# A change to a kernel

A Trainium2 kernel in raw Bass. Each change is traced through the code before it is run; then its result is given, and at the end why.

## The inputs

From the reference program:

~~~python
D_MODEL = 2048
BATCH = 1
SEQ = 128
DEPTH = 1
DEC_BATCH = 1
DEC_SEQ = 512
PAST_LEN = 256
GRID_W = 64
N_HEADS = 16
N_KV_HEADS = 4
HEAD_DIM = 128
Q_GROUP = N_HEADS // N_KV_HEADS
ATTN_WIDTH = N_HEADS * HEAD_DIM
KV_WIDTH = N_KV_HEADS * HEAD_DIM
WINDOW = 128
BLOCK = 128
CONV_WIDTH = D_MODEL // 2
CONV_KERNEL = 31
N_EXPERTS = 16
D_EXPERT = D_MODEL // 2
EC_FACTOR = 2
ROPE_BASE = 10000.0
EPS = 1e-6
N_MOD = 6
NEG = -1e30
SPLITS = (2 * CONV_WIDTH,
          2 * CONV_WIDTH + ATTN_WIDTH,
          2 * CONV_WIDTH + ATTN_WIDTH + KV_WIDTH,
          2 * CONV_WIDTH + ATTN_WIDTH + 2 * KV_WIDTH,
          2 * CONV_WIDTH + ATTN_WIDTH + 2 * KV_WIDTH + D_MODEL)
IN_COLS = 2 * CONV_WIDTH + ATTN_WIDTH + 2 * KV_WIDTH + 2 * D_MODEL
kernel_name = "hybrid_diffusion_conformer_swa_ec_step"
_drawn_inputs = setup_inputs
def setup_inputs(seed: int = 0) -> dict:
    key = jax.random.key(seed)
    ks = jax.random.split(key, 32)
    f32 = jnp.float32
    nrm = lambda k, shp, s: jax.random.normal(k, shp, f32) * s
    D = D_MODEL
    return {
        "x_prompt": nrm(ks[0], (BATCH, SEQ, D), 1.0),
        "x_sample": nrm(ks[1], (DEC_BATCH, DEC_SEQ, D), 1.0),
        "c": nrm(ks[2], (DEC_BATCH, D), 1.0),
        "cache_k": nrm(ks[3], (DEC_BATCH, DEPTH, PAST_LEN, N_KV_HEADS, HEAD_DIM), 1.0),
        "cache_v": nrm(ks[4], (DEC_BATCH, DEPTH, PAST_LEN, N_KV_HEADS, HEAD_DIM), 1.0),
        "c_ctx": nrm(ks[5], (D,), 1.0),
        "w_ada": nrm(ks[6], (DEPTH, D, N_MOD * D), 0.5 * D ** -0.5),
        "b_ada": nrm(ks[7], (DEPTH, N_MOD * D), 0.01),
        "norm1_g": 1.0 + nrm(ks[8], (DEPTH, D), 0.01),
        "w_in": nrm(ks[9], (DEPTH, D, IN_COLS), D ** -0.5),
        "conv_dw": nrm(ks[10], (DEPTH, CONV_KERNEL, CONV_WIDTH), CONV_KERNEL ** -0.5),
        "conv_dw_b": nrm(ks[11], (DEPTH, CONV_WIDTH), 0.01),
        "conv_ln_g": 1.0 + nrm(ks[12], (DEPTH, CONV_WIDTH), 0.01),
        "conv_ln_b": nrm(ks[13], (DEPTH, CONV_WIDTH), 0.01),
        "w_conv_out": nrm(ks[14], (DEPTH, CONV_WIDTH, D), CONV_WIDTH ** -0.5),
        "attn_sink": nrm(ks[15], (DEPTH, N_HEADS), 0.5),
        "w_attn_out": nrm(ks[16], (DEPTH, ATTN_WIDTH, D), ATTN_WIDTH ** -0.5),
        "w_out": nrm(ks[17], (DEPTH, D, D), D ** -0.5),
        "norm2_g": 1.0 + nrm(ks[18], (DEPTH, D), 0.01),
        "w_router": nrm(ks[19], (DEPTH, D, N_EXPERTS), D ** -0.5),
        "b_router": nrm(ks[20], (DEPTH, N_EXPERTS), 0.01),
        "w_exp_gate": nrm(ks[21], (DEPTH, N_EXPERTS, D, D_EXPERT), D ** -0.5),
        "w_exp_up": nrm(ks[22], (DEPTH, N_EXPERTS, D, D_EXPERT), D ** -0.5),
        "w_exp_down": nrm(ks[23], (DEPTH, N_EXPERTS, D_EXPERT, D), D_EXPERT ** -0.5),
        "final_norm_g": 1.0 + nrm(ks[24], (D,), 0.01),
    }
def setup_inputs(seed=0):
    import zlib
    import numpy as np
    out = dict(_drawn_inputs(seed))
    spreads = {}
    factors = {'cache_k': 6.151,
     'cache_v': 5.115,
     'b_ada': 4.327,
     'norm1_g': 5.971,
     'conv_dw_b': 8.0,
     'conv_ln_g': 8.0,
     'conv_ln_b': 8.0,
     'attn_sink': 8.0,
     'norm2_g': 8.0,
     'b_router': 8.0,
     'final_norm_g': 5.661}
    for name, (base, spread) in spreads.items():
        noise = np.random.default_rng([zlib.crc32(name.encode()), seed]).standard_normal(out[name].shape)
        drawn = base * np.exp(spread * noise) if base else spread * noise
        out[name] = __import__('jax').numpy.asarray(drawn.astype(out[name].dtype))
    for name, factor in factors.items():
        out[name] = (out[name] * factor).astype(out[name].dtype)
    return out
~~~

## The kernel

This version passes the check below. Parts that the changes do not touch are left out, as marked.

~~~python
import concourse.bass as bass
from concourse import mybir
from concourse.alu_op_type import AluOpType as ALU
F32 = mybir.dt.float32
F32R = mybir.dt.float32r
U32 = mybir.dt.uint32
ACT = mybir.ActivationFunctionType
AX = mybir.AxisListType.X
ds = bass.ds
D = 2048
KT = D // 128
NL = 512
NC = 128
N = NL + NC
PAST = 256
NH, NKV, HD = 16, 4, 128
GROUP = NH // NKV
CW = D // 2
CT = CW // 128
TAPS = 31
PAD = TAPS // 2
NE = 16
FT = (D // 2) // 128
CAPL, CAPC = 2 * NL // NE, 2 * NC // NE
CAP = CAPL + CAPC
EPS = 1e-6
SCALE = HD ** -0.5
NEG = -1e30
HALF = N // 2
ZW = PAD + NL + 2 * PAD + NC + PAD
CO = ZW - 2 * PAD
UNIT = 2048
RAW, SPL = 4, 2
A1, QN, GN, SN, TN, CN, ON = 2 * KT, 24, 16, 32, 16, 8, 16
ADA = 6 * KT
U = 4
US = 8
G_Q = A1
G_G = G_Q + QN
G_S = G_G + GN
G_T = G_S + 3 * SN
G_C = G_T + TN
G_O = G_C + CN
G_E = G_O + ON
CREDIT = SPL
CONDW = 62
SLOTS = CAP
PIECES = 2 * KT + 2 * FT
EU = PIECES // 2
ERING = 12
LEAD = ERING - 2
AHEAD = 3
ROW = D + 16
TURNS = 6
def ada_use(j):
    return raw_use(j if j < 2 else j + 2, 0, 1, 0, 0)
def ada_of(j):
    return j // 2 + (KT if j % 2 else 0)
def raw_use(first, stride, body, i, k):
    at = first + stride * k
    return at % RAW, at // RAW + i * (body * stride // RAW)
def build(nc, a, out):
    def sem(name):
        return nc.alloc_semaphore(name)
# ... lines 65 to 68 left out
    Y0 = S0 + 2 * SPL * UNIT * 4
    Z0 = 229344
    names = {}
    def at(name, shape, dtype, offset):
        offset = (offset + 31) // 32 * 32
        names[name] = nc.alloc_sbuf_tensor_at(name, shape, dtype, offset=offset)
        size = 4
        for x in shape[1:]:
            size *= x
        assert offset + size <= Z0, (name, offset + size)
        return names[name], offset + size
# ... lines 80 to 85 left out
    SMALL = o
# ... lines 87 to 96 left out
    ident, o = at("ident", [128, 128], F32, o)
    ones, o = at("ones", [128, 128], F32, o)
# ... lines 99 to 152 left out
    xres, o = at("xres", [128, 3, N], F32, o)
    sq, o = at("sq", [128, N], F32, o)
    ssum, o = at("ssum", [128, N], F32, o)
    xst, o = at("xst", [128, 2, 5, 128], F32, o)
    zst, o = at("zst", [128, 2, 5, 128], F32, o)
    cprod, _ = at("cprod", [128, 2, NE, KT], F32, o - N * 4)
    wrg, o = at("wrg", [128, 2, KT, NE], F32, o)
    wr, o = at("wr", [128, KT, NE], F32, o)
    assert o <= ON0, (o, ON0)
    shslot, o = at("shslot", [SLOTS, D], F32, ON0)
    g2slot, o = at("g2slot", [SLOTS, D], F32, o)
    cst, o = at("cst", [128, 5, NE], F32, o)
    brow, o = at("brow", [128, NE], F32, o)
    csum, o = at("csum", [128, 2, NE], F32, o)
    rstat, o = at("rstat", [128, 4, 5], F32, o)
    assert o <= SMALL - 512, (o, SMALL)
    stage, o = at("stage", [128, 3, 2, KT], F32, ON0 + 6 * N * 4)
    rowsb, o = at("rowsb", [96, 128], F32, o)
    assert o <= ON0 + 2 * D * 4
    lg5, o = at("lg5", [128, 5, NE], F32, Y0)
    sm5b, o = at("sm5b", [128, 5], F32, o)
    rs16, o = at("rs16", [128, 5, 16], F32, o)
    work, o = at("work", [16, N], F32, o)
    vals, o = at("vals", [16, SLOTS], F32, o)
    idxu, o = at("idxu", [16, SLOTS], U32, o)
    idxf, o = at("idxf", [16, SLOTS], F32, o)
    gate_all, o = at("gate_all", [SLOTS, NE], F32, o)
    idx_all, o = at("idx_all", [SLOTS, NE], U32, o)
    xe, o = at("xe", [SLOTS, ROW], F32, o)
# ... lines 182 to 197 left out
    pu = nc.alloc_psum_tensor("pu", [128, 4, 512], F32)
    ps = nc.alloc_psum_tensor("ps", [128, 2, 512], F32)
    pt = nc.alloc_psum_tensor("pt", [128, 2, 512], F32)
    def dr(name, shape):
        return nc.dram_tensor(name, shape, F32).ap()
# ... lines 203 to 220 left out
    const_made, fold_made = sem("const_made"), sem("fold_made")
    cond_ready = sem("cond_ready")
    sq_made, sq_summed = sem("sq_made"), sem("sq_summed")
    norm_mm, norm_t, norm_sq = sem("norm_mm"), sem("norm_t"), sem("norm_sqrt")
    vec_done = sem("vec_done")
    xn_ready = sem("xn_ready")
    h_hi, h_lo = sem("h_hi"), sem("h_lo")
    tabs_loaded = sem("tabs_loaded")
    rope_b, rope_swapped, rope_out, rope_stored = sem("rope_b"), sem("rope_swapped"), sem("rope_out"), sem("rope_stored")
    rope_a = sem("rope_a")
    v_read, v_tr, v_tok, v_stored, vx_stored = sem("v_read"), sem("v_tr"), sem("v_tok"), sem("v_stored"), sem("vx_stored")
    glu_sig, glu_z = sem("glu_sig"), sem("glu_z")
    z_zero = sem("z_zero")
    values_loaded = sem("values_loaded")
    kv_loaded, q_loaded = sem("kv_loaded"), [sem("q_loaded0"), sem("q_loaded1")]
    att_qk, att_nm, att_exp, att_pn = sem("att_qk"), sem("att_nm"), sem("att_exp"), sem("att_pn")
    att_tr, att_pt, att_pv, att_out = sem("att_tr"), sem("att_pt"), sem("att_pv"), sem("att_out")
    att_v = sem("att_v")
    att_stored = [sem("att_stored0"), sem("att_stored1")]
# ... lines 240 to 247 left out
    mix_sum, mix_hi, mix_lo = sem("mix_sum"), sem("mix_hi"), sem("mix_lo")
    x_res = [sem(f"x_res{i}") for i in range(3)]
    res_done, res_sq, res_sum = sem("res_done"), sem("res_sq"), sem("res_sum")
    stage_made, rows_turned, rows_out = sem("stage_made"), sem("rows_turned"), sem("rows_out")
    rows_stored, gscrow_loaded, slots_loaded = sem("rows_stored"), sem("gscrow_loaded"), sem("slots_loaded")
    rt_loaded, wrg_made, cst_sum, cst_mm = sem("rt_loaded"), sem("wrg_made"), sem("cst_sum"), sem("cst_mm")
    post_tr, post_mm, x_turned, z_turned = sem("post_tr"), sem("post_mm"), sem("x_turned"), sem("z_turned")
    acc_stored, z_stored = [sem("acc_stored0"), sem("acc_stored1")], [sem("z_stored0"), sem("z_stored1")]
    sq_mm, rstd_stored = sem("sq_mm"), sem("rstd_stored")
    rt_pe, rt_vec, rt_act = sem("rt_pe"), sem("rt_vec"), sem("rt_act")
    unit_loaded = [sem(f"unit_loaded{i}") for i in range(ERING)]
    ex_hi, ex_lo, ex_mm = sem("ex_hi"), sem("ex_lo"), sem("ex_mm")
    xe_loaded, xe_made = sem("xe_loaded"), sem("xe_made")
    psu_mm, psu_hi, psu_lo = sem("psu_mm"), sem("psu_hi"), sem("psu_lo")
    hid_silu, hid_done = sem("hid_silu"), sem("hid_done")
    y_made, y_free, y_added = sem("y_made"), sem("y_free"), sem("y_added")
    fin_sq, fin_c, fin_root, fin_scaled = sem("fin_sq"), sem("fin_c"), sem("fin_root"), sem("fin_scaled")
    fin_tr, fin_vec, fin_act, fin_stored = sem("fin_tr"), sem("fin_vec"), sem("fin_act"), sem("fin_stored")
    pool_passed, vec_passed = sem("pool_passed"), sem("vec_passed")
    SEGS = [(0, 0, 0, HALF), (HALF, 1, 0, NL - HALF), (NL, 1, NL - HALF, HALF)]
    def att_steps():
        return [(h, j) for h in range(GROUP) for j in range(NL // 128 + 1)]
    STEPS = att_steps()
    NS = len(STEPS)
    CUT = [min(3 * k, NS) for k in range(US + 1)]
    ON_MM = CREDIT + QN + GN + SN + TN + 2 * CN
    def keys_of(j):
        lo, hi = max(0, j - 1), min(NL // 128, j + 2)
        return lo, hi
    def sync_program(sp):
        def load(src, slot, use, first=False):
            if not first:
                sp.wait_ge(raw_freed[slot], 2 * use)
            sp.dma_start(raw[:, slot, :], src).then_inc(raw_loaded[slot], 16)
# ... lines 282 to 305 left out
        def expert_unit(e, j):
            sp.dma_start(ering[:, (j + LEAD) % ERING, :],
                         a["w_experts"][e * EU + j]).then_inc(unit_loaded[(j + LEAD) % ERING], 16)
        for j in range(EU):
            if j < ERING - LEAD:
                sp.wait_ge(raw_freed[j], 2 * (G_E // RAW))
            if j == ERING - LEAD:
                sp.wait_ge(dense_mm, ON_MM + ON)
            if j >= ERING:
                sp.wait_ge(ex_lo, j - ERING + 1)
# ... lines 316 to 324 left out
        for q in range(5):
            for h in range(2):
                sp.wait_ge(fin_vec, 2 * q + h + 1)
                sp.wait_ge(fin_act, 2 * q + h + 1)
                sp.dma_start(out["y"][8 * h:8 * h + 8, :, 128 * q:128 * q + 128].rearrange("k p n -> p k n"),
                             fout[:, q, 8 * h:8 * h + 8, :]).then_inc(fin_stored, 16)
        sp.wait_ge(fin_stored, 16 * 10)
    def pool_program(pool):
        def settle():
            pool.sem_inc(pool_passed, 1)
        pool.memset(ident[:, :], 0.0).then_inc(const_made, 1)
        pool.memset(ones[:, :], 1.0 / D).then_inc(const_made, 1)
        pool.memset(condw[:, :, :], 0.0).then_inc(const_made, 1)
        pool.wait_ge(const_made, 3)
        pool.affine_select(out=ident[:, :], in_=ident[:, :], compare_op=ALU.not_equal, fill=1.0, base=0,
                           pattern=[[-1, 128]], channel_multiplier=1).then_inc(const_made, 1)
        for dst, name in ((bada, "b_ada"), (norms, "norms"), (taps, "taps"), (convp, "convp"),
                          (sinks, "sinks")):
            pool.dma_start(dst[:], a[name]).then_inc(small_loaded, 16)
# ... lines 344 to 347 left out
        def store_v(n):
            pool.wait_ge(v_read, n + 1)
            pool.dma_start(out["v"][n], vst[:, NL:N]).then_inc(vx_stored, 16)
            pool.wait_ge(v_tok, n + 1)
            pool.dma_start(v_d[n], vtk[:, :].rearrange("p (t d) -> p t d", d=HD)).then_inc(v_stored, 16)
        def rotate(n, dst, state=None):
            pool.wait_ge(rope_b, n + 1)
            settle()
            for q in range(4):
                s = q ^ 1
                pool.dma_start(rbs[32 * q:32 * q + 32, :], rb[32 * s:32 * s + 32, :]).then_inc(rope_swapped, 16)
            pool.wait_ge(rope_out, n + 1 + 1)
            settle()
            pool.dma_start(dst, ro[:, :]).then_inc(rope_stored, 16)
            if state is not None:
                pool.dma_start(state, ro[:, NL:N]).then_inc(rope_stored, 16)
# ... lines 364 to 369 left out
        def load_group(i):
            pool.wait_ge(rope_stored, 16 * (2 * NKV + NH))
            pool.wait_ge(v_stored, 16 * NKV)
            load_q(i, 0)
            pool.wait_ge(att_qk, NS * i + 10)
            settle()
            pool.dma_start(ktg[:, 0:N], kT_d[i]).then_inc(kv_loaded, 16)
            pool.dma_start(ktg[:, N:N + PAST], a["cache_k"][i]).then_inc(kv_loaded, 16)
            pool.wait_ge(att_pv, NS * i + 1)
            settle()
            pool.dma_start(vg[:, 0:5, :], v_d[i]).then_inc(values_loaded, 16)
            pool.dma_start(vg[:, 5:7, :], a["cache_v"][i]).then_inc(values_loaded, 16)
        def load_q(i, h):
            pool.wait_ge(att_qk, NS * i + 5 * h + 5)
            settle()
            pool.dma_start(qh[:, h % 2, :], qT_d[i * GROUP + h]).then_inc(q_loaded[h % 2], 16)
# ... lines 386 to 408 left out
        def gate_load(m, which):
            pool.dma_start(gl[:, m % 2, :], th_d[which * KT + m]).then_inc(gl_loaded[m % 2], 16)
# ... lines 411 to 434 left out
        def load_x(t):
            pool.dma_start(xres[:, t % 3, :], a["x"][:, t, :]).then_inc(x_res[t % 3], 16)
        pool.wait_ge(dense_mm, ON_MM)
        for t in range(3):
# ... lines 439 to 450 left out
        for t in range(ON):
            cols = slice(128 * t, 128 * t + 128)
            if t + 3 < ON:
                pool.wait_ge(post_mm, t + 1)
                pool.wait_ge(res_sq, t + 1)
                load_x(t + 3)
# ... lines 457 to 462 left out
        def gather(e):
            pool.indirect_dma_start(xe[:, :], None, z_d[:, :],
                                    bass.IndirectOffsetOnAxis(ap=idx_all[:, e:e + 1], axis=0)).then_inc(xe_loaded, 16)
        def scatter(e):
            pool.indirect_dma_start(acc_d[:, :], bass.IndirectOffsetOnAxis(ap=idx_all[:, e:e + 1], axis=0), ysl[:, :],
                                    None, compute_op=ALU.add).then_inc(y_added, 16)
        for b in range(2):
            pool.wait_ge(z_stored[b], 16 * (ON // 2))
            pool.wait_ge(acc_stored[b], 16 * (ON // 2))
        pool.wait_ge(rstd_stored, 16)
        pool.wait_ge(rt_vec, RV_END)
# ... lines 474 to 485 left out
    RV_RSTD = 7
    RV_LOGITS = 11
    RV_AFF = 14
    RV_TOP = RV_AFF + 3 * (CAPL // 8) - 1 + 3 * (CAPC // 8) - 1 + 2
    RV_END = RV_TOP + 2
    def tensor_program(pe):
        def ada_unit(slot, use, u, bank, read=None):
            pe.wait_ge(raw_loaded[slot], 16 * (use + 1))
            if read is not None:
                pe.wait_ge(mod_ready, read)
            for kt in range(KT):
                g = 32 * (kt % 4)
                last = nc.tensor.matmul(bank[g:g + 32, 0:128], condw[:, kt, 30 - 2 * u:62 - 2 * u],
                                        raw[:, slot, kt * 128:kt * 128 + 128], start=u == 0 and kt < 4,
                                        stop=kt >= KT - 4, skip_group_check=True)
            last.then_inc(raw_freed[slot], 2)
        def row_out(bank, row, read, n):
            pe.wait_ge(ada_read, read)
            nc.tensor.matmul(bank[:, 128:128 + 2 * n], row, fold[:, 0:2 * n], start=True,
                             stop=True).then_inc(ada_turned, 1)
        def dense(d, p, dk, pk, hi, lo, k0, k1, off, kts):
            for kt in range(k0, k1):
                w = off + kt * 128
                for c in range(2):
                    o = pu[:, 2 * pk + c, 0:HALF]
                    cols = slice(c * HALF, c * HALF + HALF)
                    nc.tensor.matmul(o, whi[:, dk, w:w + 128], hi[:, kt, cols], start=kt == 0, stop=False)
                    nc.tensor.matmul(o, whi[:, dk, w:w + 128], lo[:, kt, cols], start=False, stop=False)
                    last = nc.tensor.matmul(o, wlo[:, dk, w:w + 128], hi[:, kt, cols], start=False,
                                            stop=kt == kts - 1)
            if k1 == kts:
                last.then_inc(dense_mm, 1)
        def dense_start(d, p, i=0, body=0):
            pe.wait_ge(hi_ready, d + 1)
            pe.wait_ge(lo_ready, d + 1)
            pe.wait_ge(psum_free[p % 2], i * (body // 2) + (p // 2 + 1))
        def mean_over_channels(src, dst, width, signal):
            for c in range(2):
                last = nc.tensor.matmul(dst[:, c, 0:width], ones[:, :], src[:, c * width:(c + 1) * width],
                                        start=True, stop=True)
            last.then_inc(signal, 1)
# ... lines 527 to 535 left out
        def first_units(kt):
            for d in range(2):
                if kt == 0:
                    dense_start(d, d)
                pe.wait_ge(h_hi, kt + 1)
                pe.wait_ge(h_lo, kt + 1)
                dense(d, d, d, d, hhi, hlo, kt, kt + 1, 0, KT)
# ... lines 543 to 571 left out
        def qk(i, n):
# ... lines 573 to 583 left out
            else:
                nc.tensor.matmul(ps[:, 0, 0:NC], qb, ktg[:, NL:N], start=True, stop=True).then_inc(att_qk, 1)
        def qk_past(i, n):
            h, j = STEPS[n]
            if j < NL // 128:
                pe.wait_ge(att_pt, i * NS + n + 1)
                nc.tensor.matmul(ps[:, 1, 0:PAST], qh[:, h % 2, 128 * j:128 * j + 128], ktg[:, N:N + PAST], start=True,
                                 stop=True).then_inc(att_qk, 1)
        def turn(i, n):
            h, j = STEPS[n]
            lo, hi = keys_of(j)
            blocks = hi - lo + 2 if j < 4 else 1
            pe.wait_ge(att_pn, i * NS + (n + 1))
            pe.wait_ge(att_out, i * NS + n + 1)
            for b in range(blocks):
                last = nc.tensor.transpose(pt[:, 0, 128 * b:128 * b + 128] if b < 4 else ps[:, 1, 0:128],
                                           pn[:, 128 * b:128 * b + 128], ident[:, :])
            last.then_inc(att_tr, 1)
        def pv(i, n):
            h, j = STEPS[n]
            lo, hi = keys_of(j)
            vs = [*range(lo, hi), 5, 6] if j < 4 else [4]
            if n == 0:
                pe.wait_ge(values_loaded, i * 32 + 32)
            pe.wait_ge(att_pt, i * NS + (n + 1) + 1)
            for b, v in enumerate(vs):
                last = nc.tensor.matmul(pt[:, 0, 0:128], vg[:, v, :], pt_sb[:, 128 * b:128 * b + 128],
                                        start=b == 0, stop=b == len(vs) - 1)
            last.then_inc(att_pv, 1)
# ... lines 613 to 618 left out
                def part(k0, k1):
                    dense(d, d, k % 2, k % 2, hhi, hlo, k0, k1, 0, KT)
# ... lines 621 to 647 left out
        D_T = QN + GN + SN
# ... lines 649 to 664 left out
        nc.tensor.transpose(ps[0:96, 0, 0:128], stage[:, :, :, :].rearrange("p r s k -> p (r s k)"),
                            ident[:, :]).then_inc(rows_turned, 1)
        pe.wait_ge(ln_hi, CT)
        pe.wait_ge(ln_lo, CT)
# ... lines 669 to 675 left out
        def post(t):
            pe.wait_ge(res_done, t + 1)
            if t:
                pe.wait_ge(x_turned, t)
                pe.wait_ge(z_turned, t)
            for q in range(5):
                last = nc.tensor.transpose(ps[:, q // 4, 128 * (q % 4):128 * (q % 4) + 128],
                                           xres[:, t % 3, 128 * q:128 * q + 128], ident[:, :])
            last.then_inc(post_tr, 1)
            if t == 0:
                pe.wait_ge(cst_sum, 1)
                nc.tensor.matmul(pt[:, 0, 0:2 * NE], ones[:, :], csum[:, :, :].rearrange("p s e -> p (s e)"),
                                 start=True, stop=True).then_inc(cst_mm, 1)
                pe.wait_ge(wrg_made, 1)
            for q in range(5):
                last = nc.tensor.matmul(pt[:, 1, NE * q:NE * q + NE], xres[:, t % 3, 128 * q:128 * q + 128],
                                        wrg[:, q // 4, t, :], start=t == 0 and q == 0, stop=t == ON - 1,
                                        skip_group_check=True)
            last.then_inc(post_mm, 1)
        for t in range(ON):
            d, p = D_T + TN + CN + t, D_T + TN + 2 * CN + t
            dense_start(d, p)
            dense(d, p, t % 2, t % 2, hhi, hlo, 0, KT, 0, KT)
            if t:
                post(t - 1)
        post(ON - 1)
        pe.wait_ge(res_sum, ON)
        for q in range(5):
            last = nc.tensor.matmul(pt[:, 1, 5 * NE + q:5 * NE + q + 1], ssum[:, 128 * q:128 * q + 128], ones[:, 0:1],
                                    start=False, stop=True, skip_group_check=True)
        last.then_inc(sq_mm, 1)
        pe.wait_ge(x_turned, ON)
        pe.wait_ge(z_turned, ON)
        pe.wait_ge(rt_vec, RV_AFF)
        for q in range(5):
            last = nc.tensor.transpose(ps[0:16, q // 4, 128 * (q % 4):128 * (q % 4) + 128], lg5[:, q, :], ident[:, :])
        last.then_inc(rt_pe, 1)
        pe.wait_ge(rt_vec, RV_TOP)
        nc.tensor.transpose(pt[0:SLOTS, 0, 0:NE], vals[:, :], ident[0:16, 0:16])
        nc.tensor.transpose(pt[0:SLOTS, 0, NE:2 * NE], idxf[:, :], ident[0:16, 0:16]).then_inc(rt_pe, 1)
        def slots_turn(g, made, turn, bank):
            pe.wait_ge(xe_made, made)
            pe.wait_ge(psu_lo, turn + 1)
            for k in range(4):
                c = 128 * (4 * g + k)
                last = nc.tensor.transpose(ps[:, bank, SLOTS * k:SLOTS * k + SLOTS], xe[:, c:c + 128],
                                           ident[0:SLOTS, 0:SLOTS])
            last.then_inc(psu_mm, 1)
        def hid_turn(made, turn, bank):
            pe.wait_ge(hid_done, made)
            pe.wait_ge(psu_lo, turn + 1)
            for k in range(4):
                last = nc.tensor.transpose(ps[:, bank, SLOTS * k:SLOTS * k + SLOTS], hid[:, 128 * k:128 * k + 128],
                                           ident[0:SLOTS, 0:SLOTS])
            last.then_inc(psu_mm, 1)
# ... lines 731 to 771 left out
    def scalar_program(act):
        def split_hi(slot, use, d, dk):
            act.wait_ge(raw_loaded[slot], 16 * (use + 1))
            act.wait_ge(dense_mm, d_done(d))
            nc.scalar.copy(whi[:, dk, :], raw[:, slot, :]).then_inc(hi_ready, 1)
            act.wait_ge(hi_ready, d + 1)
            act.sem_inc(raw_freed[slot], 1)
        def ada_read_out(slot, use, bank, row):
            act.wait_ge(raw_freed[slot], 2 * use + 2)
            nc.scalar.copy(row, bank[:, 0:128]).then_inc(ada_read, 1)
        for freed in (att_exp, att_pt, att_out):
            act.sem_inc(freed, 1)
# ... lines 784 to 792 left out
        def modulated_hi(kt):
            act.wait_ge(xn_ready, kt + 1)
            nc.scalar.copy(hhi[:, kt, :], xin[:, kt, :]).then_inc(h_hi, 1)
        rows = (row0, row1)
        for j in range(A1):
# ... lines 798 to 807 left out
        def ahead(i, k, body, first, stride, d0, count, nxt):
            if isinstance(i, int) and i * body + k + 2 >= count:
                if nxt is None:
                    return None
                m = i * body + k + 2 - count
                return (*raw_use(nxt, 1, U, 0, m), d0 + count + m)
            return (*raw_use(first, stride, body, i, k + 2), i * body + (d0 + k + 2))
        scalar_program.ahead = ahead
        for d in range(2 * NKV):
            if d < NKV:
# ... lines 818 to 821 left out
                nc.scalar.copy(vst[:, :].rearrange("p (c n) -> p c n", c=2),
                               pu[:, 2 * (d % 2):2 * (d % 2) + 2, 0:HALF]).then_inc(v_read, 1)
                act.wait_ge(v_read, d + 1)
                act.sem_inc(psum_free[d % 2], 1)
            if 1 <= d <= NKV:
                n = d - 1
                act.wait_ge(v_tr, n + 1)
                if n:
                    act.wait_ge(v_stored, 16 * n)
                nc.scalar.copy(vtk[:, 0:640], pt[:, :, :].rearrange("p b n -> p (b n)")[:, 0:640]).then_inc(v_tok, 1)
            split_hi(*raw_use(G_Q, 1, U, 0, d + 2), d + 2, d % 2)
        with act.Fori(2 * NKV // U, QN // U) as i:
# ... lines 834 to 836 left out
        def glu(i, k):
            n = i * U + k
            if k % 2 == 0:
                act.wait_ge(dense_mm, n + (QN + 1 + CREDIT))
                act.wait_ge(glu_z, i * (U // 2) + k // 2 + 1)
                nc.scalar.activation(gsig[:, :].rearrange("p (c n) -> p c n", c=2),
                                     pu[:, 2 * (k % 2):2 * (k % 2) + 2, 0:HALF], ACT.Sigmoid).then_inc(glu_sig, 1)
                act.wait_ge(glu_sig, i * (U // 2) + k // 2 + 1)
                act.sem_inc(psum_free[0], 1)
# ... lines 846 to 872 left out
        def turned(i, n):
            h, j = STEPS[n]
            lo, hi = keys_of(j)
            w = 128 * (hi - lo + 2) if j < 4 else 128
            act.wait_ge(att_tr, i * NS + (n + 1) + 1)
            last = nc.scalar.copy(pt_sb[:, 0:min(w, 512)], pt[:, 0, 0:min(w, 512)])
            if w > 512:
                last = nc.scalar.copy(pt_sb[:, 512:w], ps[:, 1, 0:w - 512])
            last.then_inc(att_pt, 1)
        def head_out(i, n):
            act.wait_ge(att_pv, i * NS + (n + 2))
            if n >= 2:
                act.wait_ge(att_stored[n % 2], (i * (NS // 2) + n // 2) * 16)
            nc.scalar.copy(ao[:, n % 2, :], pt[:, 0, 0:128]).then_inc(att_out, 1)
        def stage_s(i):
            def next_unit(k):
                slot, use, d2 = ahead(i, k, US, G_S, 3, QN + GN, SN, G_T)
                split_hi(slot, use, d2, k % 2)
# ... lines 891 to 923 left out
        D_T = QN + GN + SN
        act.wait_ge(dense_mm, D_T + CREDIT)
        for m in range(KT):
            act.wait_ge(attn_loaded[m // 2 % 4], 16 * (m // 8 + 1))
            nc.scalar.copy(hhi[:, m, :], att8[:, m % 8, :]).then_inc(attn_hi, 1)
        def ln_squares():
            for m in range(CT):
                act.wait_ge(ln_c, 1 + m + 1)
                if m >= 2:
                    act.wait_ge(ln_sum2, m - 1)
                nc.scalar.activation(lq[:, m % 2, 0:CO], zt[:, m, 0:CO], ACT.Square).then_inc(ln_sq, 1)
        def ln_root():
            act.wait_ge(ln_c, LN_R)
            nc.scalar.activation(ls2[:, 0:CO], ls3[:, 0:CO], ACT.Sqrt).then_inc(norm_sq, 1)
        def ln_swish():
            act.wait_ge(ln_c, LN_RSTD)
            for m in range(CT):
# ... lines 941 to 949 left out
                if m == 0:
                    act.wait_ge(ln_c, LN_RSTD + CT)
                nc.scalar.copy(ahi[:, m, :], row[:, 0:N]).then_inc(ln_hi, 1)
        def finish_split(t, base_d, first, n_next, n):
            if t + 2 < n:
                split_hi(*raw_use(first, 1, U, 0, t + 2), base_d + t + 2, t % 2)
            elif n_next is not None:
                split_hi(*raw_use(n_next, 1, U, 0, t + 2 - n), base_d + t + 2, t % 2)
# ... lines 958 to 966 left out
        for m in range(KT):
            act.wait_ge(mix_sum, m + 1)
            nc.scalar.copy(hhi[:, m, :], (lt2 if m % 2 else lt1)[:, 0:N]).then_inc(mix_hi, 1)
            if m % 2:
                c = m // 2
                finish_split(c, D_T + TN, G_C, G_O, CN)
        flat = ps[:, :, :].rearrange("p b n -> p (b n)")[:, 0:N].rearrange("p (t c) -> p t c", c=128)
        def tokens_out(t):
            act.wait_ge(post_tr, t + 1)
            if t >= 2:
                act.wait_ge(acc_stored[t % 2], 16 * (t // 2))
            nc.scalar.copy(xst[:, t % 2, :, :], flat).then_inc(x_turned, 1)
        for t in range(ON):
            if t:
                tokens_out(t - 1)
            act.wait_ge(res_done, t + 1)
            if t:
                act.wait_ge(res_sum, t)
            nc.scalar.activation(sq[:, :], xres[:, t % 3, :], ACT.Square).then_inc(res_sq, 1)
            finish_split(t, D_T + TN + CN, G_O, None, ON)
        tokens_out(ON - 1)
        act.wait_ge(rt_vec, 2)
        nc.scalar.activation(rstat[:, 0, :], rstat[:, 1, :], ACT.Sqrt).then_inc(rt_act, 1)
        act.wait_ge(rt_vec, RV_LOGITS)
        nc.scalar.activation(lg5[:, :, :], lg5[:, :, :], ACT.Exp).then_inc(rt_act, 1)
        def unit_hi(e, j):
            slot = (j + LEAD) % ERING
            act.wait_ge(unit_loaded[slot], 32 * e + 16 * (j // ERING + 1))
            nc.scalar.copy(ehi[:, j % AHEAD, :], ering[:, slot, :]).then_inc(ex_hi, 1)
        def turned_hi(dst, turn, bank):
            act.wait_ge(psu_mm, turn + 1)
            nc.scalar.copy(dst, ps[:, bank, 0:4 * SLOTS].rearrange("p (k s) -> p k s", k=4)).then_inc(psu_hi, 1)
        def silu(e, h):
            act.wait_ge(ex_mm, e * EU + 8 * (h + 1))
            nc.scalar.activation(hid[:, :], pu[0:SLOTS, 2 * h, :], ACT.Silu).then_inc(hid_silu, 1)
        act.wait_ge(dense_mm, ON_MM + ON)
        for j in range(AHEAD):
            unit_hi(0, j)
# ... lines 1005 to 1036 left out
    def d_done(d):
        D_C = QN + GN + SN + TN
        if isinstance(d, int):
            prev = d - SPL
            if prev < D_C:
                return prev + 1 + CREDIT
            if prev < D_C + CN:
                return D_C + 2 * (prev - D_C + 1) + CREDIT
            return prev + CN + 1 + CREDIT
        return d + (1 + CREDIT - SPL)
    LN_R = 1 + CT + 2
    LN_RSTD = LN_R + 4
    ln_sum2 = sem("ln_sum2")
    def vector_program(vec):
        chain = [0]
        def link(ins):
            chain[0] += 1
            ins.then_inc(vec_done, 1)
            vec.wait_ge(vec_done, chain[0])
        def split_lo(slot, use, d, dk):
            vec.wait_ge(hi_ready, d + 1)
            nc.vector.tensor_tensor(wlo[:, dk, :], raw[:, slot, :], whi[:, dk, :].bitcast(F32),
                                    ALU.subtract).then_inc(lo_ready, 1)
            vec.wait_ge(lo_ready, d + 1)
            vec.sem_inc(raw_freed[slot], 1)
# ... lines 1062 to 1070 left out
        def add_bias(turned, rows, bank, n):
            vec.wait_ge(ada_turned, turned)
            nc.vector.tensor_tensor(mod[:, rows, :], bank[:, 128:128 + 2 * n].rearrange("p (a c) -> p a c", c=2),
                                    bada[:, rows].unsqueeze(2).to_broadcast([128, n, 2]), ALU.add).then_inc(mod_ready, 1)
# ... lines 1075 to 1094 left out
        for kt in range(KT):
            link(nc.vector.tensor_tensor(xin[:, kt, :], xin[:, kt, :], rstd[:, :], ALU.mult))
            add_bias(kt + 1, slice(kt, kt + KT + 1, KT), pt[:, kt % 2, :], 2)
            vec.wait_ge(mod_ready, kt + 1)
            link(nc.vector.scalar_tensor_tensor(out=gsc[:, kt, :], in0=mod[:, KT + kt, :], scalar=1.0,
# ... lines 1100 to 1103 left out
                                    ALU.mult, ALU.add).then_inc(xn_ready, 1)
            vec.wait_ge(h_hi, kt + 1)
            nc.vector.tensor_tensor(hlo[:, kt, :], xin[:, kt, :], hhi[:, kt, :].bitcast(F32),
                                    ALU.subtract).then_inc(h_lo, 1)
        def rotate(i, d, k, n):
            vec.wait_ge(dense_mm, d + (1 + CREDIT))
            src = pu[:, 2 * (k % 2):2 * (k % 2) + 2, 0:HALF]
            vec.wait_ge(rope_out, n + 1)
            nc.vector.tensor_tensor(ra[:, :].rearrange(c2, c=2), src, cost[:, :].rearrange(c2, c=2),
                                    ALU.mult).then_inc(rope_a, 1)
            nc.vector.tensor_tensor(rb[:, :].rearrange(c2, c=2), src, sint[:, :].rearrange(c2, c=2),
                                    ALU.mult).then_inc(rope_b, 1)
            vec.wait_ge(rope_b, n + 1)
            vec.sem_inc(psum_free[k % 2], 1)
            vec.wait_ge(rope_swapped, n * 64 + 64)
            if i is None:
                stored = 32 * n
            else:
                stored = n * 16 + 16 * NKV
# ... lines 1123 to 1163 left out
        def maxima(i, n):
            h, j = STEPS[n]
            lo, hi = keys_of(j)
            w = 128 * (hi - lo)
            s = i * NS + n
            vec.wait_ge(att_qk, s + 11)
            v = i * (4 * NS) + 4 * n
            if j < 4:
                nc.vector.reduce_max(mx[:, 0:1], ps[:, 1, 0:PAST], AX).then_inc(att_v, 1)
                vec.wait_ge(att_v, v + 1)
                vec.sem_inc(vec_passed, 1)
                m0 = 128 if j == 0 else 0
                nc.vector.tensor_tensor_reduce(out=sm[:, 0:w], in0=ps[:, 0, 0:w], in1=mask[:, m0:m0 + w], scale=1.0,
                                               scalar=mx[:, 0:1], op0=ALU.add, op1=ALU.max,
                                               accum_out=mx[:, 1:2]).then_inc(att_v, 1)
            else:
                nc.vector.reduce_max(mx[:, 1:2], ps[:, 0, 0:NC], AX).then_inc(att_v, 2)
            vec.wait_ge(att_v, v + 2)
            nc.vector.tensor_scalar(nm[:, 0:1], mx[:, 1:2], -SCALE, negsink[:, ds(i * GROUP + h, 1)], ALU.mult,
                                    ALU.min).then_inc(att_nm, 1)
        def normalise(i, n):
            h, j = STEPS[n]
            lo, hi = keys_of(j)
            w = 128 * (hi - lo) + PAST if j < 4 else NC
            v = i * (4 * NS) + 4 * n
            vec.wait_ge(att_exp, i * NS + (n + 1) + 1)
            nc.vector.reduce_sum(rd[:, 0:1], dn[:, 0:3 if j < 4 else 2], AX).then_inc(att_v, 1)
            vec.wait_ge(att_v, v + 3)
            nc.vector.reciprocal(rd[:, 1:2], rd[:, 0:1]).then_inc(att_v, 1)
            vec.wait_ge(att_v, v + 4)
            vec.wait_ge(att_tr, i * NS + n + 1)
            nc.vector.tensor_scalar(pn[:, 0:w], pe_[:, 0:w], rd[:, 1:2], None, ALU.mult).then_inc(att_pn, 1)
# ... lines 1196 to 1216 left out
            def next_unit(k):
                slot, use, d2 = ahead(i, k, US, G_S, 3, QN + GN, SN, G_T)
                split_lo(slot, use, d2, k % 2)
# ... lines 1220 to 1236 left out
        D_T = QN + GN + SN
# ... lines 1238 to 1248 left out
        def finish_split(t, base_d, first, n_next, n):
            if t + 2 < n:
                split_lo(*raw_use(first, 1, U, 0, t + 2), base_d + t + 2, t % 2)
            elif n_next is not None:
                split_lo(*raw_use(n_next, 1, U, 0, t + 2 - n), base_d + t + 2, t % 2)
        lnc = [0]
        def ln(ins):
            lnc[0] += 1
            ins.then_inc(ln_c, 1)
        def ln_link(ins):
            ln(ins)
            vec.wait_ge(ln_c, lnc[0])
        def ln_mean():
            vec.wait_ge(conv_done, TAPS * CT + 1)
            nc.vector.tensor_reduce(ls1[:, 0:CO], zt[:, :, 0:CO].rearrange("p m c -> p c m"), AX,
                                    ALU.add).then_inc(ln_sum, 1)
# ... lines 1265 to 1293 left out
        def ln_low():
            for m in range(CT):
                vec.wait_ge(ln_hi, m + 1)
                row = lt2 if m % 2 else lt1
                nc.vector.tensor_tensor(alo[:, m, :], row[:, 0:N], ahi[:, m, :].bitcast(F32),
                                        ALU.subtract).then_inc(ln_lo, 1)
# ... lines 1300 to 1343 left out
        def tokens_z(t):
            vec.wait_ge(x_turned, t + 1)
            if t == 0:
                vec.wait_ge(gscrow_loaded, 16)
            if t >= 2:
                vec.wait_ge(z_stored[t % 2], 16 * (t // 2))
            cols = slice(128 * t, 128 * t + 128)
            nc.vector.tensor_tensor(zst[:, t % 2, 0:4, :], ps[:, 0, :].rearrange("p (t c) -> p t c", c=128),
                                    gscrow[:, 0, cols].unsqueeze(1).to_broadcast([128, 4, 128]), ALU.mult)
            nc.vector.tensor_tensor(zst[:, t % 2, 4, :], ps[:, 1, 0:128], gscrow[:, 1, cols],
                                    ALU.mult).then_inc(z_turned, 1)
        for t in range(ON):
# ... lines 1356 to 1365 left out
            vec.wait_ge(res_done, t + 1)
            vec.sem_inc(psum_free[t % 2], 1)
            if t:
                tokens_z(t - 1)
            finish_split(t, D_T + TN + CN, G_O, None, ON)
            if t == 0:
                vec.wait_ge(rt_loaded, 32)
                for s in range(2):
                    nc.vector.tensor_tensor(cprod[:, s, :, :], wr[:, :, :].rearrange("p k e -> p e k"),
                                            mod[:, 3 * KT:4 * KT, s].unsqueeze(1).to_broadcast([128, NE, KT]), ALU.mult)
                    last = nc.vector.tensor_tensor(wrg[:, s, :, :], wr[:, :, :],
                                                   gsc[:, :, s].unsqueeze(2).to_broadcast([128, KT, NE]), ALU.mult)
                last.then_inc(wrg_made, 1)
                vec.wait_ge(wrg_made, 1)
                nc.vector.tensor_reduce(csum[:, :, :], cprod[:, :, :, :], AX, ALU.add).then_inc(cst_sum, 1)
            if t == 1:
                vec.wait_ge(cst_mm, 1)
                for s, q0, q1 in ((0, 0, 4), (1, 4, 5)):
                    shape = [128, q1 - q0, NE]
                    nc.vector.scalar_tensor_tensor(out=cst[:, q0:q1, :],
                                                   in0=pt[:, 0, NE * s:NE * s + NE].unsqueeze(1).to_broadcast(shape),
                                                   scalar=float(D), in1=brow[:, :].unsqueeze(1).to_broadcast(shape),
                                                   op0=ALU.mult, op1=ALU.add)
            vec.wait_ge(res_sq, t + 1)
            if t:
                vec.wait_ge(res_sum, t)
            nc.vector.tensor_tensor(ssum[:, :], ssum[:, :], sq[:, :], ALU.add).then_inc(res_sum, 1)
        tokens_z(ON - 1)
        rv = [0]
        def rt(ins):
            rv[0] += 1
            ins.then_inc(rt_vec, 1)
            vec.wait_ge(rt_vec, rv[0])
        b5 = [128, 5, NE]
        root, inv, ms, w = (rstat[:, n, :] for n in range(4))
        vec.wait_ge(sq_mm, 1)
        rt(nc.vector.tensor_scalar(ms, pt[:, 1, 5 * NE:5 * NE + 5], EPS, None, ALU.add))
        rt(nc.vector.reciprocal(inv, ms))
        vec.wait_ge(rt_act, 1)
        rt(nc.vector.tensor_tensor(w, root, root, ALU.mult))
        rt(nc.vector.tensor_tensor(w, w, ms, ALU.mult))
        rt(nc.vector.tensor_scalar(w, w, -0.5, 1.5, ALU.mult, ALU.add))
        rt(nc.vector.tensor_tensor(root, root, w, ALU.mult))
        rt(nc.vector.tensor_copy(rs16[:, :, :], root.unsqueeze(2).to_broadcast(b5)))
        assert rv[0] == RV_RSTD
        rt(nc.vector.tensor_tensor(lg5[:, :, :], pt[:, 1, 0:5 * NE].rearrange("p (t e) -> p t e", e=NE),
                                   root.unsqueeze(2).to_broadcast(b5), ALU.mult))
        rt(nc.vector.tensor_tensor(lg5[:, :, :], lg5[:, :, :], cst[:, :, :], ALU.add))
        rt(nc.vector.tensor_reduce(sm5b[:, :], lg5[:, :, :], AX, ALU.max))
        rt(nc.vector.tensor_tensor(lg5[:, :, :], lg5[:, :, :], sm5b[:, :].unsqueeze(2).to_broadcast(b5), ALU.subtract))
        assert rv[0] == RV_LOGITS
        vec.wait_ge(rt_act, 2)
        rt(nc.vector.tensor_reduce(sm5b[:, :], lg5[:, :, :], AX, ALU.add))
        rt(nc.vector.reciprocal(sm5b[:, :], sm5b[:, :]))
        rt(nc.vector.tensor_tensor(lg5[:, :, :], lg5[:, :, :], sm5b[:, :].unsqueeze(2).to_broadcast(b5), ALU.mult))
        assert rv[0] == RV_AFF
        vec.wait_ge(rt_pe, 1)
        for src, w0, w1, s0, cap in ((ps[0:16, 0, :], 0, NL, 0, CAPL), (ps[0:16, 1, 0:NC], NL, N, CAPL, CAPC)):
            for r in range(cap // 8):
                s8 = slice(s0 + 8 * r, s0 + 8 * r + 8)
                rt(nc.vector.max(vals[:, s8], src))
                rt(nc.vector.max_index(idxu[:, s8], vals[:, s8], src))
                if r + 1 < cap // 8:
                    rt(nc.vector.match_replace(work[:, w0:w1], vals[:, s8], src, -1.0))
# ... lines 1430 to 1439 left out
        def unit_lo(e, j):
            vec.wait_ge(ex_hi, e * EU + (j + 1))
            slot = (j + LEAD) % ERING
            nc.vector.tensor_tensor(elo[:, j % AHEAD, :], ering[:, slot, :], ehi[:, j % AHEAD, :].bitcast(F32),
                                    ALU.subtract).then_inc(ex_lo, 1)
        def turned_lo(dst, hi, turn, bank):
            vec.wait_ge(psu_hi, turn + 1)
            nc.vector.tensor_tensor(dst, ps[:, bank, 0:4 * SLOTS].rearrange("p (k s) -> p k s", k=4), hi.bitcast(F32),
                                    ALU.subtract).then_inc(psu_lo, 1)
        def modulate(e, g):
            vec.wait_ge(xe_loaded, 16 * (e + 1) if isinstance(e, int) else e * 16 + 16)
            cols = slice(512 * g, 512 * g + 512)
            nc.vector.scalar_tensor_tensor(out=xe[:, cols], in0=xe[:, cols], scalar=xe[:, D:D + 1], in1=shslot[:, cols],
                                           op0=ALU.mult, op1=ALU.add).then_inc(xe_made, 1)
        def gated(e, h):
            vec.wait_ge(hid_silu, 2 * e + (h + 1))
            gate = gate_all[:, e:e + 1] if isinstance(e, int) else gate_all[:, ds(e, 1)]
            nc.vector.scalar_tensor_tensor(out=hid[:, :], in0=pu[0:SLOTS, 2 * h + 1, :], scalar=gate, in1=hid[:, :],
                                           op0=ALU.mult, op1=ALU.mult).then_inc(hid_done, 1)
        def slots_y(e, h):
            vec.wait_ge(ex_mm, e * EU + (20 + 4 * h))
            if h == 0:
                vec.wait_ge(y_free, e + 1)
            cols = slice(1024 * h, 1024 * h + 1024)
            nc.vector.tensor_tensor(ysl[:, cols].rearrange(c2, c=2), pu[0:SLOTS, 2 * h:2 * h + 2, :],
                                    g2slot[:, cols].rearrange(c2, c=2), ALU.mult).then_inc(y_made, 1)
# ... lines 1466 to 1494 left out
        def fc_link(ins):
            fc[0] += 1
            ins.then_inc(fin_c, 1)
            vec.wait_ge(fin_c, fc[0])
        ss, inv, root, ms = (fst[:, n, 0:5] for n in range(4))
# ... lines 1500 to 1507 left out
        def channels_out(q):
            for h in (1, 3):
                vec.wait_ge(fin_tr, 4 * q + h + 1)
                nc.vector.tensor_tensor(fout[:, q, 4 * h:4 * h + 4, :],
                                        pu[:, h, :].rearrange("p (k n) -> p k n", k=4),
                                        norms[:, 2, 4 * h:4 * h + 4, 0:1].to_broadcast([128, 4, 128]),
                                        ALU.mult).then_inc(fin_vec, 1)
# ... lines 1515 to 1522 left out
        def _(sp):
            sync_program(sp)
        @block.gpsimd
        def _(pool):
            pool_program(pool)
        @block.tensor
        def _(pe):
            tensor_program(pe)
        @block.scalar
        def _(act):
            scalar_program(act)
        @block.vector
        def _(vec):
            vector_program(vec)
def laid_out(x):
    import numpy as np
    def f(v):
        return np.ascontiguousarray(v)
    def blocks(w, m=1):
        k, n = w.shape
        v = w.reshape(k // 128, 128, n // 128 // m, m, 128).transpose(2, 1, 3, 0, 4)
        return f(v).reshape(n // 128 // m, 128, -1)
    def per_channel(v):
        return f(np.asarray(v).reshape(-1, 128).T)
# ... lines 1547 to 1573 left out
    def columns(w, m):
        k, n = w.shape
        return w.reshape(k // 128, 128, n // m, m).transpose(2, 0, 1, 3)
# ... lines 1577 to 1579 left out
        both = np.concatenate([g, u], axis=3).reshape(2 * KT, 128, 1024)
# ... lines 1581 to 1606 left out
def kernel(**inputs):
# ... lines 1608 to 1613 left out
    for name, v in host.items():
        arrays[f"in_{name}"] = v
        args[name] = nc.dram_tensor(f"in_{name}", v.shape, F32, kind="ExternalInput").ap()
    outs = {"y": (KT, 128, N), "k": (NKV, 128, NC), "v": (NKV, 128, NC)}
    oaps = {n: nc.dram_tensor(f"out_{n}", s, F32, kind="ExternalOutput").ap() for n, s in outs.items()}
# ... lines 1619 to 1626 left out
~~~

## The check

Each version is built for the chip and then run in the instruction-level simulator with its race detector on. The run must end, and the outputs must be finite and agree with the reference within bounds. A version can fail by a data race, a semaphore race, a deadlock, NaN or inf, wrong values, a read of memory that it has not written, or a refusal by the build. The simulator fills memory that was never written with NaN and refuses most reads of bytes that still belong to an earlier tile. The race detector takes semaphore waits and drains, with what follows from them, as order. Queue order serves between TensorE's matmuls and transposes, except in the row-tile case below; on another engine it does not order a compute instruction's write after an earlier compute instruction's read, whatever the distance. It also counts as data races, when nothing orders them, two engines on one PSUM bank and 32-partition quadrant, reads included; two matmuls from different row tiles of one tiling mode into one bank and quadrant; and two Pool instructions in which different Q7 cores both read or both write the same 16 partitions, the cores being counted from each operand's start partition. A wait on an engine's compute instruction covers its earlier compute instructions. Most reads of SBUF or PSUM bytes last written under another tensor's name are refused, padding included.

## Change 1, to the kernel above

~~~diff
--- before.py
+++ after.py
@@ -169,7 +169,8 @@
     stage, o = at("stage", [128, 3, 2, KT], F32, ON0 + 6 * N * 4)
     rowsb, o = at("rowsb", [96, 128], F32, o)
     assert o <= ON0 + 2 * D * 4
-    lg5, o = at("lg5", [128, 5, NE], F32, Y0)
+    lgt, o = at("lgt", [128, 256], F32, Y0)
+    lg5, o = at("lg5", [128, 5, NE], F32, o)
     sm5b, o = at("sm5b", [128, 5], F32, o)
     rs16, o = at("rs16", [128, 5, 16], F32, o)
     work, o = at("work", [16, N], F32, o)
@@ -227,7 +228,6 @@
     h_hi, h_lo = sem("h_hi"), sem("h_lo")
     tabs_loaded = sem("tabs_loaded")
     rope_b, rope_swapped, rope_out, rope_stored = sem("rope_b"), sem("rope_swapped"), sem("rope_out"), sem("rope_stored")
-    rope_a = sem("rope_a")
     v_read, v_tr, v_tok, v_stored, vx_stored = sem("v_read"), sem("v_tr"), sem("v_tok"), sem("v_stored"), sem("vx_stored")
     glu_sig, glu_z = sem("glu_sig"), sem("glu_z")
     z_zero = sem("z_zero")
@@ -254,6 +254,7 @@
     post_tr, post_mm, x_turned, z_turned = sem("post_tr"), sem("post_mm"), sem("x_turned"), sem("z_turned")
     acc_stored, z_stored = [sem("acc_stored0"), sem("acc_stored1")], [sem("z_stored0"), sem("z_stored1")]
     sq_mm, rstd_stored = sem("sq_mm"), sem("rstd_stored")
+    lgt_zero, lgt_made, lg_turned = sem("lgt_zero"), sem("lgt_made"), sem("lg_turned")
     rt_pe, rt_vec, rt_act = sem("rt_pe"), sem("rt_vec"), sem("rt_act")
     unit_loaded = [sem(f"unit_loaded{i}") for i in range(ERING)]
     ex_hi, ex_lo, ex_mm = sem("ex_hi"), sem("ex_lo"), sem("ex_mm")
@@ -263,7 +264,7 @@
     y_made, y_free, y_added = sem("y_made"), sem("y_free"), sem("y_added")
     fin_sq, fin_c, fin_root, fin_scaled = sem("fin_sq"), sem("fin_c"), sem("fin_root"), sem("fin_scaled")
     fin_tr, fin_vec, fin_act, fin_stored = sem("fin_tr"), sem("fin_vec"), sem("fin_act"), sem("fin_stored")
-    pool_passed, vec_passed = sem("pool_passed"), sem("vec_passed")
+    passed = sem("passed")
     SEGS = [(0, 0, 0, HALF), (HALF, 1, 0, NL - HALF), (NL, 1, NL - HALF, HALF)]
     def att_steps():
         return [(h, j) for h in range(GROUP) for j in range(NL // 128 + 1)]
@@ -331,7 +332,7 @@
         sp.wait_ge(fin_stored, 16 * 10)
     def pool_program(pool):
         def settle():
-            pool.sem_inc(pool_passed, 1)
+            pool.sem_inc(passed, 1)
         pool.memset(ident[:, :], 0.0).then_inc(const_made, 1)
         pool.memset(ones[:, :], 1.0 / D).then_inc(const_made, 1)
         pool.memset(condw[:, :, :], 0.0).then_inc(const_made, 1)
@@ -688,8 +689,9 @@
                                  start=True, stop=True).then_inc(cst_mm, 1)
                 pe.wait_ge(wrg_made, 1)
             for q in range(5):
-                last = nc.tensor.matmul(pt[:, 1, NE * q:NE * q + NE], xres[:, t % 3, 128 * q:128 * q + 128],
-                                        wrg[:, q // 4, t, :], start=t == 0 and q == 0, stop=t == ON - 1,
+                g, c = 32 * (q % 4), 128 * (q // 4)
+                last = nc.tensor.matmul(pt[g:g + NE, 1, c:c + 128], wrg[:, q // 4, t, :],
+                                        xres[:, t % 3, 128 * q:128 * q + 128], start=t == 0 and q < 4, stop=t == ON - 1,
                                         skip_group_check=True)
             last.then_inc(post_mm, 1)
         for t in range(ON):
@@ -701,9 +703,14 @@
         post(ON - 1)
         pe.wait_ge(res_sum, ON)
         for q in range(5):
-            last = nc.tensor.matmul(pt[:, 1, 5 * NE + q:5 * NE + q + 1], ssum[:, 128 * q:128 * q + 128], ones[:, 0:1],
-                                    start=False, stop=True, skip_group_check=True)
+            last = nc.tensor.matmul(pt[:, 0, 192 + q:193 + q], ssum[:, 128 * q:128 * q + 128], ones[:, 0:1],
+                                    start=q == 0, stop=True, skip_group_check=True)
         last.then_inc(sq_mm, 1)
+        pe.wait_ge(lgt_made, 2)
+        nc.tensor.matmul(pt[:, 0, 0:128], lgt[:, 0:128], ident[:, :], start=False, stop=True, skip_group_check=True)
+        last = nc.tensor.matmul(pt[:, 0, 128:160], lgt[:, 128:256], ident[:, 0:32], start=False, stop=True,
+                                skip_group_check=True)
+        last.then_inc(lg_turned, 1)
         pe.wait_ge(x_turned, ON)
         pe.wait_ge(z_turned, ON)
         pe.wait_ge(rt_vec, RV_AFF)
@@ -985,6 +992,11 @@
             nc.scalar.activation(sq[:, :], xres[:, t % 3, :], ACT.Square).then_inc(res_sq, 1)
             finish_split(t, D_T + TN + CN, G_O, None, ON)
         tokens_out(ON - 1)
+        act.wait_ge(post_mm, ON)
+        act.wait_ge(lgt_zero, 1)
+        for g, w in ((0, 256), (64, 128)):
+            last = nc.scalar.copy(lgt[g:g + NE, 0:w], pt[g:g + NE, 1, 0:w])
+        last.then_inc(lgt_made, 1)
         act.wait_ge(rt_vec, 2)
         nc.scalar.activation(rstat[:, 0, :], rstat[:, 1, :], ACT.Sqrt).then_inc(rt_act, 1)
         act.wait_ge(rt_vec, RV_LOGITS)
@@ -1110,7 +1122,7 @@
             src = pu[:, 2 * (k % 2):2 * (k % 2) + 2, 0:HALF]
             vec.wait_ge(rope_out, n + 1)
             nc.vector.tensor_tensor(ra[:, :].rearrange(c2, c=2), src, cost[:, :].rearrange(c2, c=2),
-                                    ALU.mult).then_inc(rope_a, 1)
+                                    ALU.mult).then_inc(passed, 1)
             nc.vector.tensor_tensor(rb[:, :].rearrange(c2, c=2), src, sint[:, :].rearrange(c2, c=2),
                                     ALU.mult).then_inc(rope_b, 1)
             vec.wait_ge(rope_b, n + 1)
@@ -1171,7 +1183,7 @@
             if j < 4:
                 nc.vector.reduce_max(mx[:, 0:1], ps[:, 1, 0:PAST], AX).then_inc(att_v, 1)
                 vec.wait_ge(att_v, v + 1)
-                vec.sem_inc(vec_passed, 1)
+                vec.sem_inc(passed, 1)
                 m0 = 128 if j == 0 else 0
                 nc.vector.tensor_tensor_reduce(out=sm[:, 0:w], in0=ps[:, 0, 0:w], in1=mask[:, m0:m0 + w], scale=1.0,
                                                scalar=mx[:, 0:1], op0=ALU.add, op1=ALU.max,
@@ -1378,6 +1390,8 @@
                 last.then_inc(wrg_made, 1)
                 vec.wait_ge(wrg_made, 1)
                 nc.vector.tensor_reduce(csum[:, :, :], cprod[:, :, :, :], AX, ALU.add).then_inc(cst_sum, 1)
+            if t == 3:
+                nc.vector.memset(lgt[:, :], 0.0).then_inc(lgt_zero, 1)
             if t == 1:
                 vec.wait_ge(cst_mm, 1)
                 for s, q0, q1 in ((0, 0, 4), (1, 4, 5)):
@@ -1390,6 +1404,11 @@
             if t:
                 vec.wait_ge(res_sum, t)
             nc.vector.tensor_tensor(ssum[:, :], ssum[:, :], sq[:, :], ALU.add).then_inc(res_sum, 1)
+        vec.wait_ge(post_mm, ON)
+        vec.wait_ge(lgt_zero, 1)
+        for g in (32, 96):
+            last = nc.vector.tensor_copy(lgt[g:g + NE, 0:128], pt[g:g + NE, 1, 0:128])
+        last.then_inc(lgt_made, 1)
         tokens_z(ON - 1)
         rv = [0]
         def rt(ins):
@@ -1399,7 +1418,7 @@
         b5 = [128, 5, NE]
         root, inv, ms, w = (rstat[:, n, :] for n in range(4))
         vec.wait_ge(sq_mm, 1)
-        rt(nc.vector.tensor_scalar(ms, pt[:, 1, 5 * NE:5 * NE + 5], EPS, None, ALU.add))
+        rt(nc.vector.tensor_scalar(ms, pt[:, 0, 192:197], EPS, None, ALU.add))
         rt(nc.vector.reciprocal(inv, ms))
         vec.wait_ge(rt_act, 1)
         rt(nc.vector.tensor_tensor(w, root, root, ALU.mult))
@@ -1408,7 +1427,8 @@
         rt(nc.vector.tensor_tensor(root, root, w, ALU.mult))
         rt(nc.vector.tensor_copy(rs16[:, :, :], root.unsqueeze(2).to_broadcast(b5)))
         assert rv[0] == RV_RSTD
-        rt(nc.vector.tensor_tensor(lg5[:, :, :], pt[:, 1, 0:5 * NE].rearrange("p (t e) -> p t e", e=NE),
+        vec.wait_ge(lg_turned, 1)
+        rt(nc.vector.tensor_tensor(lg5[:, :, :], pt[:, 0, 0:160].rearrange("p (t e) -> p t e", e=32)[:, :, 0:NE],
                                    root.unsqueeze(2).to_broadcast(b5), ALU.mult))
         rt(nc.vector.tensor_tensor(lg5[:, :, :], lg5[:, :, :], cst[:, :, :], ALU.add))
         rt(nc.vector.tensor_reduce(sm5b[:, :], lg5[:, :, :], AX, ALU.max))
~~~

### Trace

1. The hunks in order.
 - `lgt` [128, 256] F32 (1024 bytes per partition) is placed at `Y0`; `lg5` and the tiles chained after it move up by 1024 bytes.
 - `rope_a`, `pool_passed` and `vec_passed` go. `passed` takes the increments of `settle`, `maxima` and the `ra` multiply. `lgt_zero`, `lgt_made` and `lg_turned` are new.
 - `post` swaps its operands: `wrg` is stationary, `xres` moving, output `pt[g:g+16, 1, c:c+128]`.
 - The five square-sum matmuls move from bank `pt[:, 1]` to `pt[:, 0, 192:197]`. Two matmuls of `lgt` against `ident` into `pt[:, 0, 0:160]` follow.
 - ScalarE copies quadrants 0 and 2 of `pt[:, 1]` into `lgt`; VectorE copies quadrants 1 and 3.
 - VectorE clears `lgt` at t == 3.
 - `ms` reads `pt[:, 0, 192:197]`; the first `lg5` write reads `pt[:, 0, 0:160]` after `lg_turned`.

2. `passed`: can increments from Pool and VectorE meet a wait differently? The printed code has no wait on `passed`, nor on any removed semaphore. In `rotate` the `ra` multiply comes before the `rb` multiply, and `vec.wait_ge(rope_b, n + 1)` covers earlier VectorE instructions, `ra` included. The consumer of `ra` lies in lines left out, after that wait. No semaphore race appears here.

3. The new `post` matmul. Contraction is over 128 channels; M = 16 and N = 128. For t = 0: q = 0..3 write partitions 0, 32, 64, 96 onward, columns 0:128, with `start` True; q = 4 writes partitions 0:16, columns 128:256, with `start` False. Does q = 4 accumulate on stale data? The Trainium skill's PSUM page says a first matmul clears the bits of the whole bank in the quadrants it writes. q = 0 cleared quadrant 0 of bank 1, so q = 4 finds clear bits at 128:256 and overwrites. At t = 7 and t = 15 all five have `start` False and accumulate. The four starts are in four quadrants, so none clears another's bits. These are column tiles with a full row span, so no pair of different row tiles arises.

4. Segment choice: `wrg[:, q // 4, t, :]` gives set 0 for q = 0..3 and set 1 for q = 4, as before. The product is transposed: partition 32q + e, column token.

5. Evacuation of bank 1. ScalarE waits `post_mm` >= 16, then copies `pt[0:16, 1, 0:256]` and `pt[64:80, 1, 0:128]`. VectorE waits the same and copies partitions 32:48 and 96:112. Do the two engines meet in a bank and quadrant? ScalarE has 0 and 2, VectorE 1 and 3, so no. TensorE writes no more of `pt[:, 1]` in the printed lines after `post(ON - 1)`. The destinations are disjoint partitions of `lgt`.

6. `lgt` coverage: the memset writes all 128 by 256 before `lgt_zero`; both copiers wait for it. So columns 128:256 of partitions 16 to 127, and rows 16:32 of each group, are zero under the name `lgt`, not unwritten. The two `lgt_made` increments, one per engine, make 2, and TensorE waits for 2. Each increment is on the second copy of its engine, and a wait on it covers the first.

7. Is `Y0` free at t == 3? `lgt` is now written during the output loop, where `lg5` formerly came after it. What earlier occupies `Y0` is in lines left out, so this remains unsettled. The chained tiles grow by only 1 KiB, and the full sum cannot be formed from the printed lines.

8. Bank 0 at the end. For t = 0 it held the constant product; VectorE read it at t == 1. TensorE waits `res_sum` >= 16, and VectorE issued the t == 1 reads before that increment, so the square sums do not collide with them. The first has `start=q == 0` at column 192 and clears bank 0 in all four quadrants; columns 193 to 196 then overwrite on clear bits. The two `lgt` matmuls with `start=False` write 0:128 and 128:160, also on clear bits, so they overwrite.

9. Values: `lgt[:, 0:128].T @ ident` gives [token, 32q + e] for q < 4, and `lgt[:, 128:256].T @ ident[:, 0:32]` gives q = 4 at columns 128 to 159. The view `(t e)` with e = 32, cut to `0:NE`, yields the five blocks of 16. The arithmetic is right.

10. Does anything wait in a circle? TensorE increments `sq_mm`, then waits `lgt_made` 2. ScalarE's copies need `post_mm` 16 and `tokens_out(15)`, which needs `post_tr` 16. VectorE's copies need `post_mm` 16. All of these come from `post(15)`, before TensorE's wait. `lg_turned` then follows with no dependence on `rt_vec`. The chain ends.

11. What orders TensorE's `lgt` matmuls against the read of the square sums? On VectorE the order is: copies with `lgt_made`, `tokens_z(15)`, `vec.wait_ge(sq_mm, 1)`, then `rt(... ms, pt[:, 0, 192:197], EPS ...)`. On TensorE: square sums with `sq_mm`, `pe.wait_ge(lgt_made, 2)`, then writes to `pt[:, 0, 0:160]`. Both touch bank 0 in all four quadrants, the columns differing.

12. Could the read be ordered before the matmuls? TensorE's only VectorE condition at that point is `lgt_made`, issued before `tokens_z` and thus before the `ms` read. Its next condition on `rt_vec` is `RV_AFF`, which comes after the two matmuls. So no line puts the read first.

13. Could the matmuls be ordered before the read? VectorE's `sq_mm` wait is met by an instruction that precedes them on TensorE; completion of the square sums says nothing of later matmuls. `tokens_z(15)` waits on `x_turned` 16, from ScalarE's `tokens_out(15)`, which precedes ScalarE's own `lgt` copies and knows nothing of these matmuls; its other waits are on stores. `vec.wait_ge(lg_turned, 1)` comes only after the seven operations up to `RV_RSTD`, well past the `ms` read. So no path in that direction either.

14. The Trainium skill's PSUM page says a TensorE write and a VectorE read in one bank and quadrant collide even at disjoint columns, with no arbitration by the hardware. The check counts that as a data race. The pair is unordered whichever engine is faster, and sharing bank 0 is new: formerly no matmul into the square sums' bank followed `sq_mm` before the `ms` read.

15. Later uses of bank 0: the `vals` and `idxf` transposes write `pt[0:80, 0, ...]` after `RV_TOP`, which follows VectorE's read of the logits. That pair is ordered.

16. Weighing. The values, written bits and waits in the printed code hold up; the `Y0` tenancy is unseen. The firm fault is the unordered pair on bank `pt[:, 0]`: the `lgt` turn matmuls against VectorE's `ms` read. It needs no special schedule for a detector that judges by semaphore order. The forecast is a data race by PSUM bank conflict.

Verdict before the run: it fails with a data race (chance of passing: 5 in 100).

### Result

The version failed with a data race.

~~~text
PsumBankConflict: PSUM bank conflict (core 0): DVE READ(pt) and the earlier PE WRITE(pt) both use PSUM bank 6, partitions 0-31, and nothing orders them: the earlier instruction is PE instruction #13255 and engine DVE is only synchronized with PE instructions through #13253.
Prior Instruction I-9483 :  PE Matmult out=[dt.float32@pt_set+128:[[1024, 128], [1, 32]]] in=[dt.float32@ident_64_set:[[128, 128], [1, 32]], dt.float32@lgt_129_set+128:[[256, 128], [1, 128]]] start_tensor_calc=False stop_tensor_calc=True tile_size=(128, 128) tile_position=(0, 0)  update:S[lg_turned]++1
Current Instruction I-15439 : DVE TensorScalarPtr wait:S[sq_mm]>=1 out=[dt.float32@rstat_126_set+10:[[20, 128], [1, 5]]] in=[dt.float32@pt_set+192:[[1024, 128], [1, 5]], 0.000001] op0=AluOpType.add reverse0=False op1=AluOpType.bypass reverse1=False apply_transpose=False is_tensor_scalar_addr=False is_scalar_tensor_tensor=False is_tensor_tensor_scan=False negate_second_output=False  update:S[rt_vec]++1
~~~

## Trying a fix

Steps 11 to 14 found it: PE instruction #13255, which increments `lg_turned`, writes bank 6, while DVE's `ms` read follows PE only through #13253 by `sq_mm`. TensorE must wait for `rt_vec` 1, the increment on that read, before both `lgt` matmuls.

~~~diff
--- before.py
+++ after.py
@@ -708,4 +708,5 @@
         last.then_inc(sq_mm, 1)
         pe.wait_ge(lgt_made, 2)
+        pe.wait_ge(rt_vec, 1)
         nc.tensor.matmul(pt[:, 0, 0:128], lgt[:, 0:128], ident[:, :], start=False, stop=True, skip_group_check=True)
         last = nc.tensor.matmul(pt[:, 0, 128:160], lgt[:, 128:256], ident[:, 0:32], start=False, stop=True,
~~~

The `ms` read carries the first `rt_vec` increment, so both `lgt` matmuls now follow it. No circle arises: the read needs `sq_mm`, already given, and VectorE first waits for `lg_turned` after seven `rt` operations, whose `rt_act` needs only `rt_vec` 2. Later `rt_vec` increments follow the counted one. The remaining risk is the 1024-byte shift of the chained tiles against occupants in left-out lines, and wrong values hidden so far; both look small beside the closed race. Chance of passing: 87 in 100.

The patched version passed the check.

The run confirms that the added `pe.wait_ge(rt_vec, 1)` closes the race and that no circle or second fault was behind it in the simulator; the patched version was not run on a chip. The patch cures the fault and keeps the whole change. Moving `vec.wait_ge(lg_turned, 1)` ahead of that read, in place of the added wait, would also order the pair; with both, each engine would wait for the other.

## Why change 1 failed

The check's rule that two engines on one PSUM bank and quadrant must be ordered decides the case; the PSUM page of the Trainium skill states the same hazard at disjoint columns. Before the change the read was safe because the next printed TensorE work, the `lg5` transposes into `ps`, waited for `RV_AFF`. On a chip (not run) an actual overlap would raise `PSUM_COLLISION` and could give wrong data.

The trace in hindsight. Steps 11 to 13 decided it, and they hold. Step 4's "partition 32q + e" holds only for q < 4: q = 4 lands on partition e at columns 128 to 255, as step 3 has it. Recounted: SLOTS is 64 + 16 = 80, `RV_RSTD` covers seven operations, and `lgt_made` has two increments. Step 7 left the tenancy of `Y0` open and step 2 left the consumer of `ra` in unprinted lines; the patched version keeps both changes, which settles those doubts for the simulator alone.

To carry over. When a matmul moves into a PSUM bank and quadrant that another engine also reads or writes, even at other columns, check for waits that order that access against the new write, one way or the other; a semaphore raised by an earlier matmul does not cover later ones.
